# Transposing the xb, gate and kv projection blocks with VectorE quadrant transposes instead of TensorE and PSUM

A Trainium2 kernel in raw Bass, reviewed for correctness before it was run.

## The reference

~~~python
import math
import jax, jax.numpy as jnp
from jax import lax
import numpy as np
D_MODEL = 2048
BATCH = 1
SEQ = 256
DEPTH = 2
CHUNK = 64
EPS = 1e-6
RET_HEADS = 8
RET_DK = 128
RET_DV = 128
RET_QK_WIDTH = RET_HEADS * RET_DK
RET_WIDTH = RET_HEADS * RET_DV
LRU_WIDTH = D_MODEL // 2
LRU_BLOCKS = 8
LRU_BW = LRU_WIDTH // LRU_BLOCKS
CONV_WIDTH = 4
LRU_C = 8.0
HYB_IN = 2 * RET_QK_WIDTH + 2 * RET_WIDTH + 2 * LRU_WIDTH
HYB_OUT = RET_WIDTH + LRU_WIDTH
ROPE_BASE = 10000.0
ATT_HEADS = 32
ATT_KV = 4
ATT_GROUP = ATT_HEADS // ATT_KV
ATT_HD = 64
ATT_QKV = (ATT_HEADS + 2 * ATT_KV) * ATT_HD
WINDOW = 128
WIN_CHUNKS = WINDOW // CHUNK
FF = 4 * D_MODEL
N_EVEN = (DEPTH + 1) // 2
N_ODD = DEPTH // 2
kernel_name = 'hybrid_retention_rglru_swa_sink_trunk'
def rmsnorm(x, w):
    xf = x.astype(jnp.float32)
    y = xf * lax.rsqrt(jnp.mean(xf * xf, axis=-1, keepdims=True) + EPS)
    return (y * w.astype(jnp.float32)).astype(x.dtype)
def rotary(x, pos):
    half = x.shape[-1] // 2
    freqs = ROPE_BASE ** (-jnp.arange(half, dtype=jnp.float32) / half)
    ang = pos[:, None] * freqs[None, :]
    cos = jnp.cos(ang)[None, :, None, :]
    sin = jnp.sin(ang)[None, :, None, :]
    x1, x2 = x[..., :half], x[..., half:]
    return jnp.concatenate([x1 * cos - x2 * sin, x1 * sin + x2 * cos], axis=-1)
def retention(q, k, v):
    B, S, H, dk = q.shape
    dv = v.shape[-1]
    N = S // CHUNK
    log_g = jnp.log1p(-jnp.power(2.0, -5.0 - jnp.arange(H, dtype=jnp.float32)))
    j = jnp.arange(CHUNK, dtype=jnp.float32)
    dmat = jnp.exp(log_g[:, None, None] * jnp.abs(j[:, None] - j[None, :]))
    qc = q.reshape(B, N, CHUNK, H, dk)
    kc = k.reshape(B, N, CHUNK, H, dk)
    vc = v.reshape(B, N, CHUNK, H, dv)
    s_intra = jnp.einsum('bnjhd,bnlhd->bnhjl', qc, kc) * dmat[None, None]
    intra = jnp.einsum('bnhjl,bnlhe->bnjhe', s_intra, vc)
    k_dec = kc * jnp.exp(log_g[None, :] * (CHUNK - 1 - j)[:, None])[:, :, None]
    kv = jnp.einsum('bnlhd,bnlhe->nbhde', k_dec, vc)
    chunk_decay = jnp.exp(log_g * CHUNK)[None, :, None, None]
    def step(state, kv_i):
        return chunk_decay * state + kv_i, state
    _, s_before = lax.scan(step, jnp.zeros_like(kv[0]), kv)
    q_dec = qc * jnp.exp(log_g[None, :] * (j + 1.0)[:, None])[:, :, None]
    inter = jnp.einsum('bnjhd,nbhde->bnjhe', q_dec, s_before)
    return (intra + inter).reshape(B, S, H, dv)
def lru_combine(e1, e2):
    a1, b1 = e1
    a2, b2 = e2
    return a1 * a2, a2 * b1 + b2
def rg_lru_block(xb, gate, conv_w, conv_b, w_a, b_a, w_x, b_x, lam):
    B, S, W = xb.shape
    xf = xb.astype(jnp.float32)
    xp = jnp.pad(xf, ((0, 0), (CONV_WIDTH - 1, 0), (0, 0)))
    xc = conv_b.astype(jnp.float32) + xp[:, 0:S] * conv_w[0]
    for tap in range(1, CONV_WIDTH):
        xc = xc + xp[:, tap:tap + S] * conv_w[tap]
    xblk = xc.reshape(B, S, LRU_BLOCKS, LRU_BW)
    r = jax.nn.sigmoid(jnp.einsum('bsnc,ncd->bsnd', xblk, w_a.astype(jnp.float32)).reshape(B, S, W) + b_a)
    i = jax.nn.sigmoid(jnp.einsum('bsnc,ncd->bsnd', xblk, w_x.astype(jnp.float32)).reshape(B, S, W) + b_x)
    log_a = -LRU_C * r * jax.nn.softplus(-lam.astype(jnp.float32))
    a = jnp.exp(log_a)
    mult = jnp.sqrt(-jnp.expm1(2.0 * log_a))
    mult = jnp.where(jnp.arange(S)[None, :, None] == 0, 1.0, mult)
    b = mult * i * xc
    _, h = lax.associative_scan(lru_combine, (a, b), axis=1)
    return h * jax.nn.gelu(gate.astype(jnp.float32), approximate=True)
def hybrid_mixer(h, w_in, ret_norm_w, conv_w, conv_b, w_a, b_a, w_x, b_x, lam, w_out, pos):
    B, S, _ = h.shape
    proj = h @ w_in
    cuts = [RET_QK_WIDTH, 2 * RET_QK_WIDTH, 2 * RET_QK_WIDTH + RET_WIDTH,
            2 * RET_QK_WIDTH + 2 * RET_WIDTH, 2 * RET_QK_WIDTH + 2 * RET_WIDTH + LRU_WIDTH]
    q, k, v, g, xb, gate = jnp.split(proj, cuts, axis=-1)
    q = rotary(q.reshape(B, S, RET_HEADS, RET_DK).astype(jnp.float32), pos) * (RET_DK ** -0.5)
    k = rotary(k.reshape(B, S, RET_HEADS, RET_DK).astype(jnp.float32), pos)
    v = v.reshape(B, S, RET_HEADS, RET_DV).astype(jnp.float32)
    o = retention(q, k, v)
    o = o * lax.rsqrt(jnp.mean(o * o, axis=-1, keepdims=True) + EPS)
    o = o.reshape(B, S, RET_WIDTH) * ret_norm_w.astype(jnp.float32)
    ret_out = o * jax.nn.silu(g.astype(jnp.float32))
    lru_out = rg_lru_block(xb, gate, conv_w, conv_b, w_a, b_a, w_x, b_x, lam)
    merged = jnp.concatenate([ret_out, lru_out], axis=-1).astype(h.dtype)
    return merged @ w_out
def shift_chunks(t, s):
    if s == 0:
        return t
    n = t.shape[1]
    pad = [(0, 0)] * t.ndim
    pad[1] = (s, 0)
    return jnp.pad(t, pad)[:, :n]
def swa_sink_attention(h, w_qkv, sinks, w_out):
    B, S, _ = h.shape
    N = S // CHUNK
    qkv = h @ w_qkv
    q, k, v = jnp.split(qkv, [ATT_HEADS * ATT_HD, (ATT_HEADS + ATT_KV) * ATT_HD], axis=-1)
    q = q.reshape(B, N, CHUNK, ATT_KV, ATT_GROUP, ATT_HD)
    k = k.reshape(B, N, CHUNK, ATT_KV, ATT_HD)
    v = v.reshape(B, N, CHUNK, ATT_KV, ATT_HD)
    backs = list(range(WIN_CHUNKS - 1, -1, -1))
    keys = jnp.concatenate([shift_chunks(k, s) for s in backs], axis=2)
    vals = jnp.concatenate([shift_chunks(v, s) for s in backs], axis=2)
    key_back = (WIN_CHUNKS - 1) - jnp.arange(WIN_CHUNKS * CHUNK) // CHUNK
    valid = jnp.arange(N)[:, None] >= key_back[None, :]
    scores = jnp.einsum('bnqkgd,bnskd->bnkgqs', q, keys).astype(jnp.float32) * (ATT_HD ** -0.5)
    scores = jnp.where(valid[None, :, None, None, None, :], scores, -1e30)
    sink = sinks.astype(jnp.float32).reshape(ATT_KV, ATT_GROUP)[None, None, :, :, None, None]
    m = jnp.maximum(jnp.max(scores, axis=-1, keepdims=True), sink)
    p = jnp.exp(scores - m)
    probs = p / (jnp.sum(p, axis=-1, keepdims=True) + jnp.exp(sink - m))
    out = jnp.einsum('bnkgqs,bnskd->bnqkgd', probs.astype(vals.dtype), vals)
    return out.reshape(B, S, ATT_HEADS * ATT_HD) @ w_out
def sqrelu_mlp(h, w_up, w_down):
    u = jax.nn.relu(h @ w_up)
    return (u * u) @ w_down
def setup_inputs(seed: int = 0) -> dict:
    key = jax.random.key(seed)
    ks = jax.random.split(key, 20)
    f32 = jnp.float32
    nrm = lambda k, shape, scale: jax.random.normal(k, shape, f32) * scale
    u = jax.random.uniform(ks[10], (N_EVEN, LRU_WIDTH), f32, 0.9, 0.999)
    a0 = u ** (1.0 / LRU_C)
    lam = jnp.log(a0) - jnp.log1p(-a0)
    return {
        'x': nrm(ks[0], (BATCH, SEQ, D_MODEL), 1.0),
        'norm_mix_w': 1.0 + nrm(ks[1], (DEPTH, D_MODEL), 0.02),
        'norm_mlp_w': 1.0 + nrm(ks[2], (DEPTH, D_MODEL), 0.02),
        'final_norm_w': 1.0 + nrm(ks[3], (D_MODEL,), 0.02),
        'hyb_w_in': nrm(ks[4], (N_EVEN, D_MODEL, HYB_IN), D_MODEL ** -0.5),
        'ret_norm_w': 1.0 + nrm(ks[5], (N_EVEN, RET_WIDTH), 0.02),
        'lru_conv_w': nrm(ks[6], (N_EVEN, CONV_WIDTH, LRU_WIDTH), CONV_WIDTH ** -0.5),
        'lru_conv_b': nrm(ks[7], (N_EVEN, LRU_WIDTH), 0.01),
        'lru_w_a': nrm(ks[8], (N_EVEN, LRU_BLOCKS, LRU_BW, LRU_BW), LRU_BW ** -0.5),
        'lru_b_a': nrm(ks[9], (N_EVEN, LRU_WIDTH), 0.01),
        'lru_w_x': nrm(ks[11], (N_EVEN, LRU_BLOCKS, LRU_BW, LRU_BW), LRU_BW ** -0.5),
        'lru_b_x': nrm(ks[12], (N_EVEN, LRU_WIDTH), 0.01),
        'lru_lambda': lam,
        'hyb_w_out': nrm(ks[13], (N_EVEN, HYB_OUT, D_MODEL), HYB_OUT ** -0.5),
        'attn_w_qkv': nrm(ks[14], (N_ODD, D_MODEL, ATT_QKV), D_MODEL ** -0.5),
        'attn_sinks': nrm(ks[15], (N_ODD, ATT_HEADS), 0.5),
        'attn_w_out': nrm(ks[16], (N_ODD, ATT_HEADS * ATT_HD, D_MODEL), (ATT_HEADS * ATT_HD) ** -0.5),
        'mlp_w_up': nrm(ks[17], (DEPTH, D_MODEL, FF), D_MODEL ** -0.5),
        'mlp_w_down': nrm(ks[18], (DEPTH, FF, D_MODEL), FF ** -0.5),
    }
def reference(x, norm_mix_w, norm_mlp_w, final_norm_w, hyb_w_in, ret_norm_w, lru_conv_w,
              lru_conv_b, lru_w_a, lru_b_a, lru_w_x, lru_b_x, lru_lambda, hyb_w_out,
              attn_w_qkv, attn_sinks, attn_w_out, mlp_w_up, mlp_w_down):
    pos = jnp.arange(x.shape[1], dtype=jnp.float32)
    for layer in range(DEPTH):
        h = rmsnorm(x, norm_mix_w[layer])
        if layer % 2 == 0:
            e = layer // 2
            y = hybrid_mixer(h, hyb_w_in[e], ret_norm_w[e], lru_conv_w[e], lru_conv_b[e],
                             lru_w_a[e], lru_b_a[e], lru_w_x[e], lru_b_x[e], lru_lambda[e],
                             hyb_w_out[e], pos)
        else:
            o = layer // 2
            y = swa_sink_attention(h, attn_w_qkv[o], attn_sinks[o], attn_w_out[o])
        x = x + y.astype(x.dtype)
        h = rmsnorm(x, norm_mlp_w[layer])
        x = x + sqrelu_mlp(h, mlp_w_up[layer], mlp_w_down[layer]).astype(x.dtype)
    return rmsnorm(x, final_norm_w)
_drawn_inputs = setup_inputs
def setup_inputs(seed=0):
    import zlib
    import numpy as np
    out = dict(_drawn_inputs(seed))
    spreads = {}
    factors = {'norm_mix_w': 2.779,
     'final_norm_w': 8.704,
     'ret_norm_w': 6.304,
     'lru_conv_b': 3.024,
     'lru_b_a': 64.0,
     'lru_b_x': 64.0,
     'attn_sinks': 64.0,
     'norm_mlp_w': 8.0}
    for name, (base, spread) in spreads.items():
        noise = np.random.default_rng([zlib.crc32(name.encode()), seed]).standard_normal(out[name].shape)
        drawn = base * np.exp(spread * noise) if base else spread * noise
        out[name] = __import__('jax').numpy.asarray(drawn.astype(out[name].dtype))
    for name, factor in factors.items():
        out[name] = (out[name] * factor).astype(out[name].dtype)
    return out
~~~

## The kernel before

This version passed the check below.

Parts that the change does not touch are left out, as marked.

~~~python
from contextlib import ExitStack
import numpy as np
import concourse.bass as bass
from concourse import mybir
from concourse.alu_op_type import AluOpType as ALU
ACT = mybir.ActivationFunctionType
F32 = mybir.dt.float32
F32R = mybir.dt.float32r
AX_X = mybir.AxisListType.X
P = 128
QUAD = 32
QUADRANTS = P // QUAD
D_MODEL = 2048
SEQ = 256
TT = SEQ // P
KT = D_MODEL // P
NB = 512
COLS = D_MODEL // NB
FF = 4 * D_MODEL
CHUNKS = FF // D_MODEL
CHUNK = 64
EPS = 1e-6
RET_HEADS = 8
RET_DK = 128
HG = NB // RET_DK
LRU_BLOCKS = 8
LG = LRU_BLOCKS // 2
TAPS = 4
LRU_C = 8.0
GELU_2C = 2.0 * float(np.sqrt(2.0 / np.pi))
HD = 64
GROUP = 8
KV = 4
PAIRS = GROUP // 2
SCALE = HD ** -0.5
MASKED = -1e30
DECAY_W = SEQ + P
UNITS = 4
HALVES = 8
RING = 4
AHEAD = 4
MIX_IN = [("xb", 0), ("gate", 0), ("q", 0), ("k", 0), ("v", 0), ("g", 0),
          ("xb", 1), ("gate", 1), ("q", 1), ("k", 1), ("v", 1), ("g", 1)]
MIX_COL = {"q": 0, "k": 2, "v": 4, "g": 6, "xb": 8, "gate": 10}
RESIDUAL = [("res", j) for j in range(COLS)]
def mlp_blocks(last_kind):
    blocks = []
    for c in range(CHUNKS):
        blocks += [("up", j) for j in range(COLS)]
        blocks += [(last_kind if c == CHUNKS - 1 else "down", j) for j in range(COLS)]
    return blocks
BLOCKS = (MIX_IN + RESIDUAL + mlp_blocks("res")
          + [("kv", 0)] + [("aq", g) for g in range(KV)] + RESIDUAL + mlp_blocks("fin"))
NBLK = len(BLOCKS)
MIX_OUT0 = len(MIX_IN)
MLP0 = MIX_OUT0 + COLS
QKV0 = MLP0 + 2 * CHUNKS * COLS
ATT_OUT0 = QKV0 + 1 + KV
MLP1 = ATT_OUT0 + COLS
PERIOD = 2 * COLS
NORM_OF = [0] * MIX_OUT0 + [None] * COLS + [1] * 32 + [2] * (1 + KV) + [None] * COLS + [3] * 32
BY_ACT = {"xb", "gate", "q", "k", "v", "g", "kv", "aq", "up"}
TURNED = {"xb", "gate", "q", "k", "g", "kv", "aq", "up", "res"}
BY_QUADRANT = {"up", "res"}
SPLIT = {"g", "up", "res"}
PLAIN = TURNED - SPLIT
FROM_STAGE = {"xb", "gate", "kv", "aq"}
TURN_AT = {"aq": 0, "q": 4, "k": 4, "g": 4, "xb": 2, "gate": 2, "kv": 2}
QUADRANTS_AT = {"up": {1: 4, 2: 6, 3: 6}, "res": {1: 4, 2: 6, 3: 6}}
STATIONARY_STARTS = ({MIX_OUT0, MLP0, QKV0, ATT_OUT0, MLP1}
                     | {m + PERIOD * c + COLS for m in (MLP0, MLP1) for c in range(CHUNKS)})
WOVEN = ({MIX_OUT0, QKV0, ATT_OUT0}
         | {m + COLS * n for m in (MLP0, MLP1) for n in range(2 * CHUNKS)})
WOVEN_ORDER = ([(0, k) for k in range(6)] + [(1, 0), (1, 1), (0, 6), (0, 7)]
               + [(1, k) for k in range(2, 8)])
def piece(b, k):
    for first in (b, b - 1):
        if first in WOVEN:
            d, h = WOVEN_ORDER[HALVES * (b - first) + k]
            return first + d, h
    return b, k
def late(b):
    return 2 if b in WOVEN else 0
LRU_IN_SLOT = {2: 0, 3: 1, 4: 2, 5: 3, 8: 4, 9: 5, 10: 6, 11: 7}
LRU_BEFORE = {2: 4, 4: 6, 5: 8}
def lru_steps(b, k):
    return [(LRU_IN_SLOT[b - d], d * HALVES + k) for d in (1, 0) if b - d in LRU_IN_SLOT]
ATT_LATE = 1
def total(kinds, each):
    out = [0]
    for kind, _ in BLOCKS:
        out.append(out[-1] + (each if kind in kinds else 0))
    return out
INIT_HALVES = 2 * COLS
N_EVAC_ACT = total(BY_ACT, TT)
N_EVAC_DVE = total({"res", "down", "fin"}, TT)
N_TURNED = total(TURNED, 2)
N_SPLIT = total(SPLIT, 2)
def out_at(kind, b):
    return (max(QUADRANTS_AT[kind]) if kind in BY_QUADRANT else TURN_AT[kind]) + 1 + late(b)
N_SQUARED = total({"up"}, TT)
N_SUMS = total({"res", "fin"}, TT)
class Slot:
    def __init__(self, b, i=None):
        self.b, self.i = b, i
    def plus(self, start, per):
        return start if self.i is None else self.i * per + start
    def halves(self, n):
        return self.plus(self.b * HALVES + n, PERIOD * HALVES)
    def count(self, table, at, more=0):
        x = self.b + at
        per = table[x + PERIOD] - table[x] if self.i is not None else 0
        return self.plus(table[x] + more, per)
def run_slots(engine, body):
    def line(first, last):
        for b in range(first, last):
            body(Slot(b))
    line(0, MLP0 + 1)
    with engine.Fori(0, CHUNKS - 1) as i:
        for b in range(MLP0 + 1, MLP0 + 1 + PERIOD):
            body(Slot(b, i))
    line(MLP0 + 1 + PERIOD * (CHUNKS - 1), MLP1 + 1)
# ... lines 123 to 126 left out
def row_groups(b):
    return [0, 2, 3, 1] if MIX_OUT0 <= b < MIX_OUT0 + COLS else [0, 1, 2, 3]
def rope_table():
    half = RET_DK // 2
# ... lines 131 to 139 left out
def build(nc, t):
    ctx = ExitStack()
    with ctx:
        def sb(name, shape, dt=F32):
            return ctx.enter_context(nc.sbuf_tensor(name, shape, dt))
        def sem(name):
            return ctx.enter_context(nc.semaphore(name))
# ... lines 147 to 166 left out
        AREA = 12300
# ... lines 168 to 214 left out
        acc = ctx.enter_context(nc.psum_tensor("acc", [P, 2, TT, NB], F32))
        bank = ctx.enter_context(nc.psum_tensor("bank", [P, 4, NB], F32))
# ... lines 217 to 285 left out
        V_NORM = [0, KT, 2 * KT, 3 * KT]
        V_RET, V_CONV = 4 * KT, 4 * KT + 8
        V_CB, V_BA, V_BX, V_LAM = V_CONV + 32, V_CONV + 40, V_CONV + 48, V_CONV + 56
# ... lines 289 to 306 left out
        def _(sp):
            x_dram = t["x"].rearrange("a (t p) d -> p (a t) d", p=P)
            sp.dma_start(ident[:, :], t["ident"]).then_inc(ident_loaded, 16)
            def load_x(j):
                sp.dma_start(x[:, :, j * NB:(j + 1) * NB], x_dram[:, :, j * NB:(j + 1) * NB]).then_inc(x_loaded[j], 16)
            def load(slot, view):
                for q in range(UNITS):
# ... lines 314 to 360 left out
        def _(pool):
            nc.gpsimd.memset(xb_t[:, :, 0:TAPS - 1], 0.0).then_inc(zeroed, 1)
            rows = [("norm_mlp_w", 0, KT), ("norm_mix_w", 1, 2 * KT), ("norm_mlp_w", 1, 3 * KT)]
            for name, layer, r0 in rows:
                pool.dma_start(vec_rows[r0:r0 + KT, 0, :],
                               t[name][layer].rearrange("(k p) -> k p", p=P)).then_inc(vecs_loaded, 16)
            for name, r0, n in (("ret_norm_w", 0, 8), ("lru_conv_w", 8, 32), ("lru_conv_b", 40, 8),
                                ("lru_b_a", 48, 8), ("lru_b_x", 56, 8), ("lru_lambda", 64, 8)):
                src = t[name][0]
                src = src.rearrange("w (k p) -> (w k) p", p=P) if name == "lru_conv_w" else \
                    src.rearrange("(k p) -> k p", p=P)
                pool.dma_start(vec_rows[r0:r0 + n, 1, :], src).then_inc(vecs_loaded, 16)
            pool.dma_start(rope[:, :, :], t["rope"].rearrange("(t p) d -> p t d", p=P)).then_inc(rope_loaded, 16)
            def load_gate_w(half):
# ... lines 375 to 383 left out
            links = [0]
            def link(ins):
                links[0] += 1
                ins.then_inc(pool_chain, 1)
                pool.wait_ge(pool_chain, links[0])
            for n in range(LRU_BLOCKS):
                if n == LG:
# ... lines 391 to 393 left out
                    load_decay(1)
                pool.wait_ge(turned_out, INIT_HALVES + N_TURNED[1 + 6 * (n // LG) + 1])
                if n > 0:
                    pool.wait_ge(lru_done, n)
# ... lines 398 to 402 left out
                nc.gpsimd.tensor_tensor(gel2[:, :], gel[:, :], g, ALU.mult).then_inc(gelu_done, 1)
            pool.wait_ge(turned_out, INIT_HALVES + N_TURNED[MIX_OUT0])
            pool.dma_start(sink.rearrange("p g h -> p (g h)"), t["attn_sinks"][0].partition_broadcast(P)
                           ).then_inc(late_loaded, 16)
            pool.dma_start(final_w[:, :], t["final_norm_w"].partition_broadcast(P)).then_inc(final_loaded, 16)
        @block.scalar
        def _(act):
            def cut_hi(slot, n):
# ... lines 411 to 413 left out
                if h % 2 == 0:
                    act.wait_ge(raw_loaded[h // 2], slot.plus(16 * (slot.b + d + 1), 16 * PERIOD))
                if slot.b * HALVES + n >= RING:
                    act.wait_ge(half_used, slot.halves(n - RING + 1))
                nc.scalar.activation(w_hi[:, h % RING], raw[:, h // 2, 2 * (h % 2):2 * (h % 2) + 2, :],
                                     ACT.Copy).then_inc(hi_ready, 1)
            def turned_parts(hi, kt, scale, n_turned, n_banks, by_quadrant=False):
                act.wait_ge(turned, n_turned)
                src = (turn if by_quadrant else bank)[:, n_banks, :].rearrange("p (k s) -> p k s", k=2)
                if scale is None:
                    nc.scalar.activation(hi[:, kt:kt + 2, :], src, ACT.Copy).then_inc(turned_hi, 1)
                else:
                    nc.scalar.activation(hi[:, kt, :], src[:, 0, :], ACT.Copy, scale=vec(scale))
                    nc.scalar.activation(hi[:, kt + 1, :], src[:, 1, :], ACT.Copy,
                                         scale=vec(scale + 1)).then_inc(turned_hi, 1)
            def square_sums(norm, j):
                for tt in range(TT):
                    if (norm, j, tt) != (0, 0, 0):
                        act.wait_ge(summed, TT * (COLS * norm + j) + tt)
                    nc.scalar.activation(junk[:, :], x[:, tt, j * NB:(j + 1) * NB], ACT.Square,
                                         accum_out=sums[:, norm, tt, j:j + 1]).then_inc(summed, 1)
            def root(norm):
                act.wait_ge(ms_ready, norm + 1)
                nc.scalar.activation(rms[:, norm, :], ms[:, norm, :], ACT.Sqrt).then_inc(rms_ready, 1)
            def leave(slot, kind, j):
                b = slot.b - 1
                act.wait_ge(half_used, slot.halves(late(b)))
                norm = NORM_OF[b]
                act.wait_ge(rinv_ready, norm + 1)
                for tt in range(TT):
                    src = acc[:, b % 2, tt, :]
                    s = rinv[:, norm, tt:tt + 1]
                    if kind == "g":
                        nc.scalar.activation(sig_g[:, tt, :], src, ACT.Sigmoid, scale=s).then_inc(sig_g_done, 1)
                    if kind == "v":
                        ins = nc.scalar.activation(v_tok[:, tt, :], src, ACT.Copy, scale=s)
                    elif kind == "kv":
                        nc.scalar.activation(v_att[:, tt, :], src[:, KV * HD:], ACT.Copy, scale=s)
                        ins = nc.scalar.activation(
                            stage[:, tt, :].rearrange("p (g two d) -> p g two d", g=KV, two=2),
                            src[:, 0:KV * HD].rearrange("p (g d) -> p g d", g=KV).unsqueeze(2)
                            .broadcast_to([P, KV, 2, HD]), ACT.Copy, scale=s)
                    else:
                        ins = nc.scalar.activation(stage[:, tt, :], src, ACT.Relu if kind == "up" else ACT.Copy, scale=s)
                    ins.then_inc(evac_act, 1)
                if kind == "up":
                    for tt in range(TT):
                        act.wait_ge(evac_act, slot.count(N_EVAC_ACT, -1, tt + 1))
                        nc.scalar.activation(stage[:, tt, :], stage[:, tt, :], ACT.Square).then_inc(squared, 1)
            def lru(n, step):
                if step == 5:
                    act.wait_ge(gates_done, n + 1)
                    act.wait_ge(soft_ready, 1)
                    for m, col in enumerate((V_BA, V_BX)):
                        nc.scalar.activation(ri[:, m, :], bank[:, 3, m * SEQ:(m + 1) * SEQ], ACT.Sigmoid,
                                             bias=vec(col + n)).then_inc(sig_done, 1)
                    act.wait_ge(poly_done, n + 1)
                    nc.scalar.activation(gel[:, :], gel2[:, :], ACT.Sigmoid, scale=GELU_2C).then_inc(gelsig_done, 1)
                if step == 6:
                    act.wait_ge(sig_done, 2 * n + 1)
                    nc.scalar.activation(a_lru[:, :], ri[:, 0, :], ACT.Exp,
                                         scale=soft[:, 6, n:n + 1]).then_inc(a_done, 1)
                    nc.scalar.activation(th[:, :], ri[:, 0, :], ACT.Tanh,
                                         scale=soft[:, 7, n:n + 1]).then_inc(th_done, 1)
                if step == 7:
                    act.wait_ge(th_safe, n + 1)
                    nc.scalar.activation(th[:, :], th[:, :], ACT.Sqrt).then_inc(root_done, 1)
                if step == 9:
                    act.wait_ge(lru_done, n + 1)
                    nc.scalar.activation(b_hi[:, 8 + n, :], h_lru[:, :], ACT.Copy).then_inc(lru_hi, 1)
            def retention(half, k):
                if k == 4:
                    act.wait_ge(ret_out, half + 1)
                    for tt in range(TT):
                        nc.scalar.activation(o_tok[:, tt, :], bank[:, tt, :], ACT.Copy).then_inc(ret_evac, 1)
                if k == 6:
                    act.wait_ge(ret_ms_ready, half + 1)
                    nc.scalar.activation(ret_ms[:, :], ret_ms[:, :], ACT.Sqrt).then_inc(ret_rms_ready, 1)
            def attention(g, k):
                for tt in range(TT) if k == 3 else ():
                    n = TT * g + tt
                    act.wait_ge(max_done, n + 1)
                    for h in range(GROUP):
                        s = bank[:, 2 - 2 * tt + h // PAIRS, P * (h % PAIRS):P * (h % PAIRS) + P]
                        nc.scalar.activation(probs[:, tt, h, :], s, ACT.Exp, scale=SCALE,
                                             bias=neg_m[:, tt, h:h + 1], accum_out=den[:, tt, h:h + 1])
                    nc.scalar.activation(den_s[:, tt, :], den_s[:, tt, :], ACT.Exp).then_inc(exp_done, 1)
                for tt in range(TT) if k == 6 + ATT_LATE else ():
                    act.wait_ge(att_done, TT * g + tt + 1)
                    nc.scalar.activation(b_hi[:, PAIRS * g:PAIRS * (g + 1), tt * P:(tt + 1) * P],
                                         bank[:, 2 - 2 * tt, :].rearrange("p (q s) -> p q s", q=PAIRS),
                                         ACT.Copy).then_inc(att_hi, 1)
            def post(slot, k):
                b = slot.b - 1
                if b < 0:
                    return
                kind, j = BLOCKS[b]
                if k == late(b) and kind in BY_ACT:
                    leave(slot, kind, j)
                if k == 1 + late(b) and kind in ("res", "fin"):
                    act.wait_ge(evac_dve, slot.count(N_EVAC_DVE, 0))
                    square_sums(next_norm(b), j)
                if kind in SPLIT and k == out_at(kind, b):
                    hi, _, kt, scale = target(b)
                    for m in range(2):
                        turned_parts(hi, kt + 2 * m, None if scale is None else scale + 2 * m,
                                     slot.count(N_TURNED, -1, INIT_HALVES + m + 1), m, kind in BY_QUADRANT)
                if k == 4 and kind == "res" and j == COLS - 1:
                    root(next_norm(b))
            act.dma_start(vec_rows[0:KT, 0, :],
                          t["norm_mix_w"][0].rearrange("(k p) -> k p", p=P)).then_inc(norm0_loaded, 16)
            act.wait_ge(vecs_ready, 1)
            def x_parts(j):
                for m in range(2):
                    turned_parts(a_hi, COLS * j + 2 * m, COLS * j + 2 * m, 2 * j + m + 1, 2 * (j % 2) + m)
            for j in range(2):
                x_parts(j)
                cut_hi(Slot(0), 2 * j)
                cut_hi(Slot(0), 2 * j + 1)
            def first_slot(k):
                if k in (0, 2):
                    x_parts(2 + k // 2)
                if 3 <= k < 3 + COLS:
                    square_sums(0, k - 3)
                if k == 7:
                    root(0)
            def body(slot):
                for k in range(HALVES):
                    post(slot, k)
                    b = slot.b
                    if slot.i is None and b == 0:
                        first_slot(k)
                    if slot.i is None and b == 1 and k == 4:
                        act.wait_ge(vecs_ready, 2)
                        act.wait_ge(soft_abs, 1)
                        nc.scalar.activation(soft[:, 1, :], soft[:, 0, :], ACT.Exp, scale=-1.0).then_inc(soft_exp, 1)
                    if slot.i is None and b - 1 >= 0 and b - 1 < NBLK:
# ... lines 551 to 560 left out
            for tt in range(TT):
                act.wait_ge(evac_dve, N_EVAC_DVE[NBLK - 1] + tt + 1)
                act.wait_ge(summed, N_SUMS[NBLK - 1] + TT * COLS + tt)
                nc.scalar.activation(junk[:, :], x[:, tt, last], ACT.Square,
                                     accum_out=sums[:, 4, tt, COLS - 1:COLS]).then_inc(summed, 1)
                act.wait_ge(ms_ready, 5 + tt)
                nc.scalar.activation(rms[:, 4, tt:tt + 1], ms[:, 4, tt:tt + 1], ACT.Sqrt).then_inc(rms_ready, 1)
                act.wait_ge(rinv_ready, 5 + tt)
                act.wait_ge(weighted, TT * (COLS - 1))
                for j in (0, 2):
                    xs = x[:, tt, j * NB:(j + 1) * NB]
                    nc.scalar.activation(xs, xs, ACT.Copy, scale=rinv[:, 4, tt:tt + 1]).then_inc(y_act, 1)
        @block.vector
        def _(dve):
            links = [0]
            def link(ins):
                links[0] += 1
                ins.then_inc(chain, 1)
                dve.wait_ge(chain, links[0])
            def cut_lo(slot, n):
# ... lines 581 to 586 left out
            def turned_parts(hi, lo, kt, scale, n_split, n_banks, by_quadrant=False):
                dve.wait_ge(turned_hi, n_split)
                src = (turn if by_quadrant else bank)[:, n_banks, :].rearrange("p (k s) -> p k s", k=2)
                if scale is None:
                    nc.vector.tensor_tensor(lo[:, kt:kt + 2, :], src, hi[:, kt:kt + 2, :].bitcast(F32),
                                            ALU.subtract).then_inc(turned_out, 1)
                else:
                    for e in range(2):
                        ins = nc.vector.scalar_tensor_tensor(
                            lo[:, kt + e, :], src[:, e, :], vec(scale + e), hi[:, kt + e, :].bitcast(F32),
                            ALU.mult, ALU.subtract)
                    ins.then_inc(turned_out, 1)
            def mean_square(norm, n_sums):
                dve.wait_ge(summed, n_sums)
# ... lines 601 to 603 left out
            def weigh(j):
                dve.wait_ge(final_loaded, 16)
                for tt in range(TT):
                    dve.wait_ge(summed, N_SUMS[NBLK - COLS + j] + TT * COLS + tt + 1)
                    xs = x[:, tt, j * NB:(j + 1) * NB]
                    nc.vector.tensor_tensor(xs, xs, final_w[:, j * NB:(j + 1) * NB], ALU.mult).then_inc(weighted, 1)
            def inverse(norm):
                dve.wait_ge(rms_ready, norm + 1)
# ... lines 612 to 645 left out
            def lru(n, step):
                xb = xb_t[:, n % LG, :]
                if step == 2:
                    link(nc.vector.tensor_scalar(xc[:, :], xb[:, 0:SEQ], vec(V_CONV + n), vec(V_CB + n),
                                                 ALU.mult, ALU.add))
                    for tap in range(1, TAPS):
# ... lines 652 to 654 left out
                        if tap < TAPS - 1:
                            link(ins)
                    ins.then_inc(conv_done, 1)
                if step == 6:
                    dve.wait_ge(th_done, n + 1)
# ... lines 660 to 696 left out
            def attention(g, k):
# ... lines 698 to 703 left out
                if k in (2, 3):
# ... lines 705 to 713 left out
                    nc.vector.tensor_scalar(neg_m[:, tt, :], mx[:, tt, :], -1.0, None,
                                            ALU.mult).then_inc(max_done, 1)
                for tt in range(TT) if k == 3 else ():
                    n = TT * g + tt
                    dve.wait_ge(exp_done, n + 1)
                    link(nc.vector.tensor_tensor(den_i[:, tt, :], den[:, tt, :], den_s[:, tt, :], ALU.add))
                    link(nc.vector.reciprocal(den_i[:, tt, :], den_i[:, tt, :]))
                    nc.vector.tensor_tensor(probs[:, tt], probs[:, tt],
                                            den_i[:, tt, :].unsqueeze(2).broadcast_to([P, GROUP, P]),
                                            ALU.mult).then_inc(probs_ready, 1)
                for tt in range(TT) if k == 4 + ATT_LATE else ():
                    n = TT * g + tt
                    dve.wait_ge(probs_turned, n + 1)
                    nc.vector.tensor_copy(probs_t[:, tt], scores(tt)).then_inc(probs_t_ready, 1)
                for tt in range(TT) if k == 6 + ATT_LATE else ():
                    dve.wait_ge(att_hi, TT * g + tt + 1)
                    to = slice(PAIRS * g, PAIRS * (g + 1)), slice(tt * P, (tt + 1) * P)
                    nc.vector.tensor_tensor(b_lo[:, to[0], to[1]],
                                            bank[:, 2 - 2 * tt, :].rearrange("p (q s) -> p q s", q=PAIRS),
                                            b_hi[:, to[0], to[1]].bitcast(F32), ALU.subtract).then_inc(att_lo, 1)
            def turn_quadrants(slot, k, kind, j):
                at = {tick + late(slot.b - 1): n for tick, n in QUADRANTS_AT[kind].items()}
                if k not in at:
                    return
                if k == min(at):
                    dve.wait_ge(turned_out, slot.count(N_TURNED, -1, INIT_HALVES))
                if k == min(at) and kind == "up":
                    dve.wait_ge(squared, slot.count(N_SQUARED, 0))
                if k == min(at) and kind == "res":
                    dve.wait_ge(evac_dve, slot.count(N_EVAC_DVE, 0))
                src = stage if kind == "up" else x[:, :, j * NB:(j + 1) * NB]
                src = src.rearrange("p t (k f c) -> p t k f c", k=COLS, f=QUADRANTS)
                dst = turn.rearrange("p m (k t a c) -> p t (m k) a c", k=2, t=TT, a=QUADRANTS)
                done = sum(n for tick, n in at.items() if tick < k)
                for n in range(done, done + at[k]):
                    a, f = divmod(n, QUADRANTS)
                    ins = nc.vector.transpose(dst[f * QUAD:(f + 1) * QUAD, :, :, a, :],
                                              src[a * QUAD:(a + 1) * QUAD, :, :, f, :])
                if k == max(at):
                    ins.then_inc(turned, 2)
            def plain_target(kind, j):
                if kind == "xb":
                    return lambda m: xb_t[:, 2 * m:2 * m + 2, TAPS - 1:]
                tile = {"gate": gate_t, "q": q_t, "k": k_t, "kv": kk_t, "aq": qq_t}[kind]
                return lambda m: tile[:, 2 * m:2 * m + 2, :]
            def post(slot, k):
                b = slot.b - 1
                if b < 0:
                    return
                kind, j = BLOCKS[b]
                if k == late(b) and kind in ("res", "down", "fin"):
                    dve.wait_ge(half_used, slot.halves(late(b)))
                    for tt in range(TT):
                        xs = x[:, tt, j * NB:(j + 1) * NB]
                        nc.vector.tensor_tensor(xs, xs, acc[:, b % 2, tt, :], ALU.add).then_inc(evac_dve, 1)
                if k == 1 + late(b):
                    if kind in "qk":
                        dve.wait_ge(rope_loaded, 16)
                        dve.wait_ge(evac_act, slot.count(N_EVAC_ACT, 0))
                        rotate()
                    if kind == "g":
                        for tt in range(TT):
                            dve.wait_ge(evac_act, slot.count(N_EVAC_ACT, -1, tt + 1))
                            link(nc.vector.tensor_tensor(turn[:, tt, :], stage[:, tt, :], sig_g[:, tt, :], ALU.mult))
                            nc.vector.tensor_tensor(turn[:, tt, :], turn[:, tt, :], o_tok[:, tt, :],
                                                    ALU.mult).then_inc(gated, 1)
                    if kind == "kv":
                        dve.wait_ge(evac_act, slot.count(N_EVAC_ACT, 0))
                        nc.vector.memset(v_even[0:CHUNK, 0, :], 0.0)
                        nc.vector.tensor_copy(v_even[CHUNK:P, 0, :], v_att[0:CHUNK, 0, :])
                        nc.vector.tensor_copy(v_even[0:CHUNK, 1, :], v_att[CHUNK:P, 0, :])
                        nc.vector.tensor_copy(v_even[CHUNK:P, 1, :], v_att[0:CHUNK, 1, :]).then_inc(values_ready, 1)
                if kind in BY_QUADRANT:
                    turn_quadrants(slot, k, kind, j)
                if kind in TURNED and k == out_at(kind, b):
                    for m in range(2):
                        if kind in SPLIT:
                            hi, lo, kt, scale = target(b)
                            turned_parts(hi, lo, kt + 2 * m, None if scale is None else scale + 2 * m,
                                         slot.count(N_SPLIT, -1, INIT_HALVES + m + 1), m, kind in BY_QUADRANT)
                        elif kind in PLAIN:
                            dve.wait_ge(turned, slot.count(N_TURNED, -1, INIT_HALVES + m + 1))
                            nc.vector.tensor_copy(plain_target(kind, j)(m),
                                                  bank[:, m, :].rearrange("p (k s) -> p k s", k=2)
                                                  ).then_inc(turned_out, 1)
                if k == 3 + late(b) and kind == "fin" and j < COLS - 1:
                    weigh(j)
                if k == 3 and kind == "res" and j == COLS - 1:
                    mean_square(next_norm(b), slot.count(N_SUMS, 0, TT * COLS))
                if k == 5 and kind == "res" and j == COLS - 1:
                    inverse(next_norm(b))
            dve.wait_ge(vecs_turned, 1)
            nc.vector.tensor_copy(vecs[:, 0:KT], bank[:, 3, 0:KT]).then_inc(vecs_ready, 1)
            dve.wait_ge(vecs_ready, 1)
            def x_parts(j):
                for m in range(2):
                    turned_parts(a_hi, a_lo, COLS * j + 2 * m, COLS * j + 2 * m, 2 * j + m + 1, 2 * (j % 2) + m)
            for j in range(2):
                x_parts(j)
                cut_lo(Slot(0), 2 * j)
                cut_lo(Slot(0), 2 * j + 1)
            def first_slot(k):
                if k in (0, 2):
                    x_parts(2 + k // 2)
                if k == 5:
                    dve.wait_ge(vecs_turned, 2)
# ... lines 820 to 862 left out
        def _(pe):
            def products(slot, k):
# ... lines 865 to 867 left out
                for e in range(2):
# ... lines 869 to 871 left out
                    for tt in range(TT):
# ... lines 873 to 876 left out
                        ins = nc.tensor.matmul(a, xl, wh, start=False, stop=last)
                ins.then_inc(half_used, 1)
            def last_products(slot):
                b = slot.b
                for tt in range(TT):
                    for k in range(HALVES - RING, HALVES):
                        if tt == 0:
                            pe.wait_ge(lo_ready, slot.halves(k + 1))
                        for e in range(2):
# ... lines 886 to 892 left out
                            ins = nc.tensor.matmul(a, xl, wh, start=False, stop=last)
                    ins.then_inc(tile_done, 1)
            def turn_block(src, banks):
                for m in range(2):
                    for e in range(2):
                        for tt in range(TT):
                            c = (2 * m + e) * P
                            ins = nc.tensor.transpose(
                                bank[:, banks + m, e * SEQ + tt * P:e * SEQ + (tt + 1) * P],
                                src[:, tt, c:c + P], ident[:, :])
                    ins.then_inc(turned, 1)
            def post(slot):
                b = slot.b - 1
# ... lines 906 to 908 left out
                if kind in FROM_STAGE:
                    pe.wait_ge(evac_act, slot.count(N_EVAC_ACT, 0))
                    src = stage
                elif kind in "qk":
# ... lines 913 to 918 left out
                if kind == "aq" and j > 0:
                    pe.wait_ge(att_lo, TT * j)
                pe.wait_ge(turned_out, slot.count(N_TURNED, -1, INIT_HALVES))
                turn_block(src, 0)
            def lru_gates(n):
# ... lines 924 to 927 left out
                if n >= LG - 1:
                    pe.wait_ge(ret_decayed, HG * (1 if n < LRU_BLOCKS - 1 else 2))
                nc.tensor.matmul(bank[:, 3, 0:SEQ], gate_w[:, 0, n % LG, :], xc[:, :], start=True, stop=True)
                nc.tensor.matmul(bank[:, 3, SEQ:2 * SEQ], gate_w[:, 1, n % LG, :], xc[:, :],
                                 start=True, stop=True).then_inc(gates_done, 1)
            def ret_score(half, h):
                if h == 0:
                    pe.wait_ge(turned_out, INIT_HALVES + N_TURNED[4 + 6 * half])
                    pe.wait_ge(sig_done, 2 * (LG * (half + 1) - 1))
                if h >= 2:
# ... lines 938 to 942 left out
            def ret_value(half, h):
                if h == 0:
                    pe.wait_ge(evac_act, N_EVAC_ACT[5 + 6 * half])
                pe.wait_ge(ret_decayed, HG * half + h + 1)
                p = p_ret[:, h % 2, :]
# ... lines 948 to 951 left out
                if h == HG - 1:
                    ins.then_inc(ret_out, 1)
            def retention(half, k):
                for what, h in {1: [(ret_score, 0), (ret_score, 1)],
# ... lines 956 to 958 left out
            def att_scores(g, tt):
                if tt == 0:
                    pe.wait_ge(masked, g + 1)
                    if g > 0:
                        pe.wait_ge(att_lo, TT * g)
                    pe.wait_ge(turned_out, INIT_HALVES + N_TURNED[QKV0 + 2 + g])
                for q in range(PAIRS):
                    for e in range(2):
                        for n in (2 * tt, 2 * tt + 1):
# ... lines 968 to 970 left out
                            ins = nc.tensor.matmul(
# ... lines 972 to 974 left out
                                kk_t[rows, g, first:first + width], start=True, stop=True)
                ins.then_inc(scores_done, 1)
            def att_turn(g, tt):
                pe.wait_ge(probs_ready, TT * g + tt + 1)
                for h in range(GROUP):
                    ins = nc.tensor.transpose(
                        bank[:, 2 - 2 * tt + h // PAIRS, P * (h % PAIRS):P * (h % PAIRS) + P],
                        probs[:, tt, h, :], ident[:, :])
                ins.then_inc(probs_turned, 1)
            def att_value(g, tt):
                pe.wait_ge(values_ready, 1)
                pe.wait_ge(probs_t_ready, TT * g + tt + 1)
                o = bank[:, 2 - 2 * tt, :].rearrange("p (q s) -> p q s", q=PAIRS)
                for n in (2 * tt, 2 * tt + 1):
                    v = v_att[:, tt, :] if n % 2 else v_even[:, n // 2, :]
                    qs = slice((n % 2) * CHUNK, (n % 2 + 1) * CHUNK)
                    for e in range(2):
                        ins = nc.tensor.matmul(
                            o[e * HD:(e + 1) * HD, :, qs], v[:, g * HD:(g + 1) * HD],
                            probs_t[:, tt, PAIRS * e:PAIRS * (e + 1), qs], start=True, stop=True)
                ins.then_inc(att_done, 1)
            def attention(g, k):
                for what, tt in {1: [(att_scores, 0)], 2: [(att_scores, 1)],
# ... lines 998 to 1008 left out
            def body(slot):
                b = slot.b
                if b >= 2:
                    if BLOCKS[b - 2][0] in BY_ACT:
                        pe.wait_ge(evac_act, slot.count(N_EVAC_ACT, -1))
                    else:
                        pe.wait_ge(evac_dve, slot.count(N_EVAC_DVE, -1))
                if b in STATIONARY_STARTS:
                    pe.wait_ge(turned_out, slot.count(N_TURNED, -1, INIT_HALVES))
                for k in range(HALVES):
                    if b == 0:
                        pe.wait_ge(turned_out, k + 1)
                    if b == MIX_OUT0 and k in LRU_BEFORE:
                        pe.wait_ge(lru_lo, LRU_BEFORE[k])
# ... lines 1023 to 1026 left out
                    if b in WOVEN and k == HALVES - 2:
                        if BLOCKS[b - 1][0] in BY_ACT:
                            pe.wait_ge(evac_act, slot.count(N_EVAC_ACT, 0))
                        else:
                            pe.wait_ge(evac_dve, slot.count(N_EVAC_DVE, 0))
                    if b - 1 in STATIONARY_STARTS and k == 0:
                        pe.wait_ge(turned_out, slot.count(N_TURNED, -1, INIT_HALVES))
                    if b < NBLK - 1 or k < HALVES - RING:
                        products(slot, k)
                    elif k == HALVES - RING:
                        last_products(slot)
                    if b == 0 and k == 5:
                        pe.wait_ge(vecs_loaded, 144)
                        pe.wait_ge(turned_out, INIT_HALVES)
                        nc.tensor.transpose(bank[:, 2, 0:4 * KT], vec_rows[0:4 * KT, 0, :], ident[0:4 * KT, 0:4 * KT])
                        nc.tensor.transpose(bank[:, 2, 4 * KT:136], vec_rows[0:72, 1, :],
                                            ident[0:72, 0:72]).then_inc(vecs_turned, 1)
                    if b == 0 and k in (1, 3):
                        j = 2 + k // 2
                        pe.wait_ge(x_loaded[j], 16)
                        pe.wait_ge(turned_out, 2 * (j - 1))
                        turn_block(x[:, :, j * NB:(j + 1) * NB], 2 * (j % 2))
                    if b > 0:
# ... lines 1050 to 1060 left out
_INS = ["x", "norm_mix_w", "norm_mlp_w", "final_norm_w", "hyb_w_in", "ret_norm_w", "lru_conv_w", "lru_conv_b",
        "lru_w_a", "lru_b_a", "lru_w_x", "lru_b_x", "lru_lambda", "hyb_w_out", "attn_w_qkv", "attn_sinks",
        "attn_w_out", "mlp_w_up", "mlp_w_down"]
def kernel(**inputs):
# ... lines 1065 to 1070 left out
    for name, a in given.items():
        arrays[f"in_{name}"] = a
        tensors[name] = nc.dram_tensor(f"in_{name}", a.shape, mybir.dt.from_np(a.dtype), kind="ExternalInput").ap()
    tensors["out"] = nc.dram_tensor("out_y", (1, SEQ, D_MODEL), F32, kind="ExternalOutput").ap()
# ... lines 1075 to 1078 left out
~~~

## The change

The blocks `xb`, `gate` and `kv` used to leave `stage` through TensorE transposes into `bank`, and a VectorE copy then moved them to `xb_t`, `gate_t` and `kk_t`. They now join the kinds that VectorE turns in 32x32 squares, and the squares are written straight into their final tile. This saves TensorE time, the PSUM round trip and the copy. A new table, `N_MOVED`, counts the blocks that still signal `turned`, while `turned_out` keeps its old totals, and ScalarE gains a wait that protects `stage`.

~~~diff
--- before.py
+++ after.py
@@ -60,14 +60,15 @@
 PERIOD = 2 * COLS
 NORM_OF = [0] * MIX_OUT0 + [None] * COLS + [1] * 32 + [2] * (1 + KV) + [None] * COLS + [3] * 32
 BY_ACT = {"xb", "gate", "q", "k", "v", "g", "kv", "aq", "up"}
 TURNED = {"xb", "gate", "q", "k", "g", "kv", "aq", "up", "res"}
-BY_QUADRANT = {"up", "res"}
+DIRECT = {"xb", "gate", "kv"}
+BY_QUADRANT = {"up", "res"} | DIRECT
 SPLIT = {"g", "up", "res"}
-PLAIN = TURNED - SPLIT
-FROM_STAGE = {"xb", "gate", "kv", "aq"}
-TURN_AT = {"aq": 0, "q": 4, "k": 4, "g": 4, "xb": 2, "gate": 2, "kv": 2}
-QUADRANTS_AT = {"up": {1: 4, 2: 6, 3: 6}, "res": {1: 4, 2: 6, 3: 6}}
+PLAIN = TURNED - SPLIT - DIRECT
+FROM_STAGE = {"aq"}
+TURN_AT = {"aq": 0, "q": 4, "k": 4, "g": 4}
+QUADRANTS_AT = {kind: {1: 4, 2: 6, 3: 6} for kind in BY_QUADRANT}
 STATIONARY_STARTS = ({MIX_OUT0, MLP0, QKV0, ATT_OUT0, MLP1}
                      | {m + PERIOD * c + COLS for m in (MLP0, MLP1) for c in range(CHUNKS)})
 WOVEN = ({MIX_OUT0, QKV0, ATT_OUT0}
          | {m + COLS * n for m in (MLP0, MLP1) for n in range(2 * CHUNKS)})
@@ -94,8 +95,9 @@
 INIT_HALVES = 2 * COLS
 N_EVAC_ACT = total(BY_ACT, TT)
 N_EVAC_DVE = total({"res", "down", "fin"}, TT)
 N_TURNED = total(TURNED, 2)
+N_MOVED = total(TURNED - DIRECT, 2)
 N_SPLIT = total(SPLIT, 2)
 def out_at(kind, b):
     return (max(QUADRANTS_AT[kind]) if kind in BY_QUADRANT else TURN_AT[kind]) + 1 + late(b)
 N_SQUARED = total({"up"}, TT)
@@ -437,8 +439,10 @@
                 nc.scalar.activation(rms[:, norm, :], ms[:, norm, :], ACT.Sqrt).then_inc(rms_ready, 1)
             def leave(slot, kind, j):
                 b = slot.b - 1
                 act.wait_ge(half_used, slot.halves(late(b)))
+                if b > 0 and BLOCKS[b - 1][0] in DIRECT:
+                    act.wait_ge(turned_out, slot.count(N_TURNED, -1, INIT_HALVES))
                 norm = NORM_OF[b]
                 act.wait_ge(rinv_ready, norm + 1)
                 for tt in range(TT):
                     src = acc[:, b % 2, tt, :]
@@ -516,9 +520,9 @@
                 if kind in SPLIT and k == out_at(kind, b):
                     hi, _, kt, scale = target(b)
                     for m in range(2):
                         turned_parts(hi, kt + 2 * m, None if scale is None else scale + 2 * m,
-                                     slot.count(N_TURNED, -1, INIT_HALVES + m + 1), m, kind in BY_QUADRANT)
+                                     slot.count(N_MOVED, -1, INIT_HALVES + m + 1), m, kind in BY_QUADRANT)
                 if k == 4 and kind == "res" and j == COLS - 1:
                     root(next_norm(b))
             act.dma_start(vec_rows[0:KT, 0, :],
                           t["norm_mix_w"][0].rearrange("(k p) -> k p", p=P)).then_inc(norm0_loaded, 16)
@@ -740,22 +744,26 @@
                 if k == min(at) and kind == "up":
                     dve.wait_ge(squared, slot.count(N_SQUARED, 0))
                 if k == min(at) and kind == "res":
                     dve.wait_ge(evac_dve, slot.count(N_EVAC_DVE, 0))
-                src = stage if kind == "up" else x[:, :, j * NB:(j + 1) * NB]
+                if k == min(at) and kind in DIRECT:
+                    dve.wait_ge(evac_act, slot.count(N_EVAC_ACT, 0))
+                src = x[:, :, j * NB:(j + 1) * NB] if kind == "res" else stage
                 src = src.rearrange("p t (k f c) -> p t k f c", k=COLS, f=QUADRANTS)
-                dst = turn.rearrange("p m (k t a c) -> p t (m k) a c", k=2, t=TT, a=QUADRANTS)
+                if kind in DIRECT:
+                    tile = {"xb": xb_t[:, :, TAPS - 1:], "gate": gate_t, "kv": kk_t}[kind]
+                    dst = tile.rearrange("p k (t a c) -> p t k a c", t=TT, a=QUADRANTS)
+                else:
+                    dst = turn.rearrange("p m (k t a c) -> p t (m k) a c", k=2, t=TT, a=QUADRANTS)
                 done = sum(n for tick, n in at.items() if tick < k)
                 for n in range(done, done + at[k]):
                     a, f = divmod(n, QUADRANTS)
                     ins = nc.vector.transpose(dst[f * QUAD:(f + 1) * QUAD, :, :, a, :],
                                               src[a * QUAD:(a + 1) * QUAD, :, :, f, :])
                 if k == max(at):
-                    ins.then_inc(turned, 2)
+                    ins.then_inc(turned_out if kind in DIRECT else turned, 2)
             def plain_target(kind, j):
-                if kind == "xb":
-                    return lambda m: xb_t[:, 2 * m:2 * m + 2, TAPS - 1:]
-                tile = {"gate": gate_t, "q": q_t, "k": k_t, "kv": kk_t, "aq": qq_t}[kind]
+                tile = {"q": q_t, "k": k_t, "aq": qq_t}[kind]
                 return lambda m: tile[:, 2 * m:2 * m + 2, :]
             def post(slot, k):
                 b = slot.b - 1
                 if b < 0:
@@ -791,9 +799,9 @@
                             hi, lo, kt, scale = target(b)
                             turned_parts(hi, lo, kt + 2 * m, None if scale is None else scale + 2 * m,
                                          slot.count(N_SPLIT, -1, INIT_HALVES + m + 1), m, kind in BY_QUADRANT)
                         elif kind in PLAIN:
-                            dve.wait_ge(turned, slot.count(N_TURNED, -1, INIT_HALVES + m + 1))
+                            dve.wait_ge(turned, slot.count(N_MOVED, -1, INIT_HALVES + m + 1))
                             nc.vector.tensor_copy(plain_target(kind, j)(m),
                                                   bank[:, m, :].rearrange("p (k s) -> p k s", k=2)
                                                   ).then_inc(turned_out, 1)
                 if k == 3 + late(b) and kind == "fin" and j < COLS - 1:
~~~

## The check

The check is the build for the chip, then a run in the instruction-level simulator with its race detector on. The run must end, and the outputs must be finite and agree with the reference within bounds. The ways it can end:

A. it passes
B. a data race: two accesses to the same memory (SBUF, PSUM or DRAM) that nothing orders, a PSUM bank conflict among them
C. a semaphore race: a wait that different increments can meet, or an increment or clear that is not ordered with a wait and can change what the wait sees
D. deadlock or hang: instructions wait on each other for ever, whether the build finds the cycle, the simulator stops, or the run times out
E. NaN or inf turns up in an output or on the way
F. wrong values: finite, but they differ from the reference by more than the check allows
G. a read of memory that was never written or still holds another tile's data, or an access out of bounds
H. the build refuses the kernel: no space, an operand or instruction that the hardware rules do not allow, or a check of the builder such as low-precision accumulation
I. the chip stops the program with an error

## The review, before the run

**`stage` reused (highest risk).** ScalarE writes it in `leave`. Previously TensorE read it, so `half_used` of the next slot covered the reuse. VectorE reads it now, and `half_used` no longer proves anything about that read.

The new line is `act.wait_ge(turned_out, slot.count(N_TURNED, -1, INIT_HALVES))`. In `leave` for block b, `slot.b` is b+1, so the count is `8 + N_TURNED[b]`, which includes block b-1.
- DIRECT blocks are 0, 1, 6, 7 and 48. Their successors 1, 2, 7, 8 and 49 all write `stage` and all take the wait. Block 1 needs 10, and block 2 needs 12.
- The write before the read is ordered by `dve.wait_ge(evac_act, slot.count(N_EVAC_ACT, 0))`, which covers both token tiles.
- Only the last of 16 transposes signals. The `up` path already relies on the same in-order completion.

**Counts on `turned_out`.** Each DIRECT block adds 2 at its last transpose, replacing two increments of 1. Every later wait on it falls on a block boundary. Only VectorE increments it.

**Counts on `turned`.** DIRECT blocks no longer raise it. The initial x blocks give 8, then q0 raises it to 9 and 10. The wait for q0 is `N_MOVED[2] + 8 + m + 1`, which is 9 and 10. Both visible steady-state waiters, ScalarE `turned_parts` and the PLAIN copy, use `N_MOVED`. In the Fori loops a period holds four `up` blocks, so `N_MOVED` advances by 8 in both loops, as `N_TURNED` does. No DIRECT block is posted inside a loop.

**Ticks.** The 4+6+6 squares make 16. For `kv`, `late` is 2, so the ticks are 3, 4 and 5, inside the eight.

**Layout.** The source is partition `32a+i`, column `128k+32f+c`. The destination is partition `32f+c`, block k, position `128t+32a+i`. That is the full transpose, with shape [32, 2, 4, 32] on both sides. `xb_t[:, :, TAPS - 1:]` is 256 wide, since the old copy matched it to 256 columns. Its row step of 259 and start of 3 elements are legal for fp32 under the Trainium skill's page on SBUF (operands start at a multiple of the element size). The three zero columns are not touched.

**`xb_t` read by the convolution on the same engine.** Order needs a semaphore here; the Trainium skill's VectorE page says the drain does not make a same-engine read-after-write safe. The gate block's `dve.wait_ge(turned_out, ...)` at k=1 of slots 2 and 8 asks for `N_TURNED[1]` and `N_TURNED[7]`, which include xb. The convolution runs at k=2.

**`gate_t` reuse.** It is rewritten in slot 8 from k=1. GpSimd's last read for n=3 ends in `gelu_done`, which the LRU product should consume before `lru_done`. That is around slot 6, k=1. The gate reader on GpSimd waits for `N_TURNED[2]` or `N_TURNED[8]`, which include gate.

**`kk_t`.** It is written once, and scores wait for `N_TURNED[QKV0 + 2 + g]`. If it shares storage with mixer buffers, those were finished some thirty slots earlier.

**PSUM.** Banks 0 and 1 lose users. The next TensorE turns (q0, q1, aq0) still wait on `turned_out` through the preceding block, so the last readers are ordered. The accumulator waits on `evac_act` and `evac_dve` are unchanged.

**Deadlock.** ScalarE in slot b+1 waits for VectorE in slot b, at the latest k=5. VectorE there needs only ScalarE work of slot b or earlier. Weight halves are cut ahead, so TensorE can finish the block that `leave` waits for.

**Least trust.** The omitted TensorE dispatch must skip DIRECT kinds. It must already skip `up` and `res`, by `BY_QUADRANT` or by `TURN_AT`, and both sets were updated. An omitted `turned` wait that still used `N_TURNED` would hang, but none is visible. The dtype of `kk_t` is also out of sight; fp32 is likely because it has no hi/lo split.

**Numerics.** A transpose moves values unchanged, and fp32 squares are already used for `up` and `res`.

Chances: A 86%, B 5%, C 1%, D 3%, E 0.5%, F 2%, G 0.5%, H 1.5%, I 0.5%.

Forecast: A

## The result

The version passed the check. It also gave the right result on a Trainium2 chip.

## An earlier try

An earlier version of this change failed with a data race:

~~~text
RaceCondition: Single-core race (core 0)
WRITE(stage) without proper synchronization with prior op READ(stage) which is DVE instruction #1168, but this WRITE is only synchronized with DVE instructions through #1167.
Prior Instruction I-4879 : DVE StreamTranspose out=[dt.float32@area_set+32:[[12300, 32], [128, 2], [256, 4], [1, 32]]] in=[dt.float32@stage_set+32768:[[1024, 32], [128, 8], [1, 32]]] 
Current Instruction I-2337 : ACT Activation wait:S[rinv_ready]>=3 out=[dt.float32@stage_set:[[1024, 128], [1, 512]]] in=[dt.float32@acc_set+1024:[[2048, 128], [1, 512]], 0, dt.float32@rinv_set+4:[[10, 128], [1, 1]], 0] func=ActivationFunctionType.Copy  update:S[evac_act]++1
~~~

From that version to this one:

~~~diff
--- before.py
+++ after.py
@@ -434,18 +434,20 @@
                         act.wait_ge(summed, TT * (COLS * norm + j) + tt)
                     nc.scalar.activation(junk[:, :], x[:, tt, j * NB:(j + 1) * NB], ACT.Square,
                                          accum_out=sums[:, norm, tt, j:j + 1]).then_inc(summed, 1)
             def root(norm):
                 act.wait_ge(ms_ready, norm + 1)
                 nc.scalar.activation(rms[:, norm, :], ms[:, norm, :], ACT.Sqrt).then_inc(rms_ready, 1)
             def leave(slot, kind, j):
                 b = slot.b - 1
                 act.wait_ge(half_used, slot.halves(late(b)))
+                if b > 0 and BLOCKS[b - 1][0] in DIRECT:
+                    act.wait_ge(turned_out, slot.count(N_TURNED, -1, INIT_HALVES))
                 norm = NORM_OF[b]
                 act.wait_ge(rinv_ready, norm + 1)
                 for tt in range(TT):
                     src = acc[:, b % 2, tt, :]
                     s = rinv[:, norm, tt:tt + 1]
                     if kind == "g":
                         nc.scalar.activation(sig_g[:, tt, :], src, ACT.Sigmoid, scale=s).then_inc(sig_g_done, 1)
                     if kind == "v":
                         ins = nc.scalar.activation(v_tok[:, tt, :], src, ACT.Copy, scale=s)
~~~

## Which parts matter

Each of these was run through the same check:

- the change without its part at lines 441 to 441 (from `norm = NORM_OF[b]`) of the kernel before: failed with a data race ("RaceCondition: Single-core race (core 0) / WRITE(stage) without proper synchronization with prior op READ(stage) which is DVE instruction #1168, but this WRITE is only synchronized with DVE instructions through #1167. / Prior Instruction I-4879 : DVE StreamTranspose out=[dt.float32@area_set+32:[[12300, 32], [128, 2], [256, 4], [1, 32]]] in=[dt.float32@stage_set+32768:[[1024, 32], [128, 8], [1, 32]]] ")
- the change without its part at lines 744 to 746 (from `src = stage if kind == "up" else x[:, :, j * NB:(j + 1) * NB]`) of the kernel before: read memory that it had not written, or went out of bounds ("RuntimeError: Attempt to read data for sbuf tensor area (id: 26) accessed memory that's partially uninitialized")
- the change without its part at lines 753 to 795 (from `ins.then_inc(turned, 2)`) of the kernel before: deadlocked ("DeadlockException: Deadlock detected! / simulate(): machine quiescent with 34 timeline(s) still parked — deadlock: /   core 0 I-1146: parked on SemWait { wait: SyncWait { sync_type: semaphore, id: 126, ant_name: Some("turned_out"), wait_mode: sem_ge_imm, wait_value: Some(10), wait_reg: None }, receive_overhead_ns: 4 }")

## Why

**The reuse of `stage` decides the case.** ScalarE fills `stage` in `leave`. VectorE now reads it 16 times per DIRECT block, where TensorE used to read it. The new order is `act.wait_ge(turned_out, slot.count(N_TURNED, -1, INIT_HALVES))`, taken when the block before is in `DIRECT`. The last square of that block raises `turned_out` by 2, and VectorE runs its queue in order. The wait therefore covers all 16 reads.

The earlier try differs only by these two lines, and so does the run with that part left out. Both end in the same race on `stage`.

**Which blocks raced.** The write waits `S[rinv_ready]>=3`, so its norm index is 2. It reads `acc_set+1024`, so the block is odd. It writes `stage` for token tile 0 with `ACT.Copy`. With `QKV0` = 48, that leaves blocks 49 and 51, and 49, the first `aq`, is the one that follows `kv`.

The prior read starts at `stage_set+32768`. With 1024 elements per partition this is partition 32, so a = 1. The output starts at partition 0, so f = 0. That gives n = 4, and the row step of 256 fits `kk_t`.

For `kv`, `late` is 2, so the 4, 6 and 6 squares fall at ticks 3, 4 and 5. Square n = 4 is the first of tick 4. The tool says that the write was ordered with VectorE through #1167, one instruction earlier.

This fits a chain through the weight halves. `half_used` needs TensorE's products, these need `lo_ready`, and with `AHEAD = 4` the last half of slot 49 is cut at tick 3. For `xb` and `gate` the squares fall at ticks 1 to 3, so the same chain may have covered them by chance. The cutting lines are left out, so this part is inferred. Without the wait, the runs reported no race at blocks 1, 2, 7 and 8, which come before 49.

**`turned_out` keeps its totals.** The signal is `ins.then_inc(turned_out if kind in DIRECT else turned, 2)`. The part from this line down to the PLAIN wait was left out in one run, which deadlocked on `turned_out` with wait value 10.

In code order, the eight initial parts bring `turned_out` to 8. Then `xb` is turned in slot 1, and its last square should add 2. After it, in slot 2, come the `gate` squares on VectorE and `leave` for block 1 on ScalarE. Both wait for 8 + `N_TURNED[1]` = 10. With the old line the `xb` squares raise `turned` instead, so 10 never arrives. The message does not name the engine of I-1146.

**`turned` has its own table.** DIRECT blocks no longer raise it, so both visible waits after the first x blocks use `N_MOVED`. For the first `q` block the PLAIN wait asks for 9 and 10, which TensorE supplies. With `N_TURNED` it would ask for 13 and 14 and hang (not run on its own).

**Source and destination.** The squares must read `stage` and write `xb_t`, `gate_t` or `kk_t`. The old `src` and `dst` lines would take `x` and fill `turn`, leaving the final tiles unwritten. That run stopped on a read of `area` that was "partially uninitialized". The same part holds the wait on `evac_act`, so the need for that wait alone is not shown.

**The convolution reads `xb_t` on the engine that wrote it.** The VectorE page cited in the review says that the drain does not make a same-engine read-after-write safe. The `gate` block's wait at tick 1 of slot 2 asks for 10, which includes `xb`. The first convolution step comes at tick 2. For the second half, slot 8 does the same with `N_TURNED[7]`. Removing this wait was not run.

**PSUM.** Banks 0 and 1 only lose users. The passing run closes the left-out TensorE dispatch, which had to skip the DIRECT kinds.

## On a chip

A simulator pass alone leaves open whether the 16 transposes, of which only the last signals, complete in order on silicon; the Trainium skill's PSUM page calls the VectorE queue strict FIFO, and the reported chip run gave the right result. Nothing shown gives a time, so whether the change saves any is open.

## The review in hindsight

The forecast was right. The deciding step was to list the DIRECT blocks "0, 1, 6, 7 and 48", name their successors, and find that each writes `stage` behind the new wait, with the count worked out as `8 + N_TURNED[b]`. The earlier try confirms that this was the place of greatest risk.

One statement is probably too strong: "`half_used` no longer proves anything about that read". The race message says that the write was still ordered with VectorE through #1167, so `half_used` or another wait in that path covered the first four squares of `kv`. The exact reach depends on cutting lines that are left out, but `AHEAD = 4` and `late` were a hint that the shifted block is the exposed one. The verdict does not depend on it.

The worry about waits on `turned` that still used `N_TURNED` was sound. It was closed for the visible lines by `N_MOVED`, and for the rest only by the run.

## What to carry to other kernels

When a read moves to another engine, look again at every wait that protected the buffer from its next writer: the old semaphore may now cover only part of the reads, or cover them by the luck of a schedule. Check the block with the latest reads first, since here the reported race was in the block whose reads come two ticks later than the others. When some producers stop raising a semaphore, keep one table per semaphore and recount every wait on both, because a target that is too high can stop the whole kernel and one that is too low can let a reader or writer through early.
